# A change to a kernel

A Trainium2 kernel in raw Bass. Each change is traced through the code before it is run; then its result is given, and at the end why.

## The inputs

From the reference program:

~~~python
D_MODEL = 1024
BATCH = 1
SEQ = 2048
DEPTH = 1
DEC_BATCH = 8
DEC_SEQ = 1
PAST_LEN = 4096
PAGE_SIZE = 128
D_MIX = D_MODEL
D_ATT = D_MIX // 2
D_POOL = D_MIX - D_ATT
N_HEADS = 8
V_DIM = D_ATT // N_HEADS
NOPE_DIM = 64
ROPE_DIM = 32
QK_DIM = NOPE_DIM + ROPE_DIM
Q_LORA = 256
KV_LORA = 128
ROPE_BASE = 10000.0
POOL_WINDOWS = (2, 4, 8, 16)
N_POOL_GROUPS = len(POOL_WINDOWS)
POOL_GROUP = D_POOL // N_POOL_GROUPS
POOL_PREV = max(POOL_WINDOWS) - 1
Q_BLOCK = 128
EPS = 1e-6
SM_SCALE = QK_DIM ** -0.5
OFF_Q = 0
OFF_KV = OFF_Q + Q_LORA
OFF_KR = OFF_KV + KV_LORA
OFF_GA = OFF_KR + ROPE_DIM
OFF_U = OFF_GA + D_ATT
OFF_GP = OFF_U + D_POOL
D_IN = OFF_GP + D_POOL
kernel_name = "hymba_mla_pool_decode_step"
_drawn_inputs = setup_inputs
def setup_inputs(seed: int = 0) -> dict:
    key = jax.random.key(seed)
    ks = jax.random.split(key, 32)
    n_pages = PAST_LEN // PAGE_SIZE
    n_pool_pages = (DEC_BATCH * n_pages * 5) // 4
    f32 = jnp.float32
    nrm = lambda k, shp, s=1.0: jax.random.normal(k, shp, f32) * s
    perm = jax.random.permutation(ks[7], n_pool_pages)[: DEC_BATCH * n_pages]
    return {
        "x_prompt": nrm(ks[0], (BATCH, SEQ, D_MODEL)),
        "x_sample": nrm(ks[1], (DEC_BATCH, DEC_SEQ, D_MODEL)),
        "c_prompt": nrm(ks[2], (BATCH, D_MODEL)),
        "c_sample": nrm(ks[3], (DEC_BATCH, D_MODEL)),
        "cache_ckv": nrm(ks[4], (DEPTH, n_pool_pages, PAGE_SIZE, KV_LORA)),
        "cache_krope": nrm(ks[5], (DEPTH, n_pool_pages, PAGE_SIZE, ROPE_DIM)),
        "state_pool": nrm(ks[6], (DEPTH, DEC_BATCH, POOL_PREV, D_POOL)),
        "page_table": perm.reshape(DEC_BATCH, n_pages).astype(jnp.int32),
        "ada_w": nrm(ks[8], (DEPTH, D_MODEL, 3 * D_MODEL), D_MODEL ** -0.5),
        "ada_b": nrm(ks[9], (DEPTH, 3 * D_MODEL), 0.02),
        "norm_w": 1.0 + nrm(ks[10], (DEPTH, D_MODEL), 0.02),
        "w_in": nrm(ks[11], (DEPTH, D_MODEL, D_IN), D_MODEL ** -0.5),
        "q_norm_w": 1.0 + nrm(ks[12], (DEPTH, Q_LORA), 0.02),
        "w_uq": nrm(ks[13], (DEPTH, Q_LORA, N_HEADS, QK_DIM), Q_LORA ** -0.5),
        "kv_norm_w": 1.0 + nrm(ks[14], (DEPTH, KV_LORA), 0.02),
        "w_uk": nrm(ks[15], (DEPTH, KV_LORA, N_HEADS, NOPE_DIM), KV_LORA ** -0.5),
        "w_uv": nrm(ks[16], (DEPTH, KV_LORA, N_HEADS, V_DIM), KV_LORA ** -0.5),
        "w_pool": nrm(ks[17], (DEPTH, N_POOL_GROUPS, POOL_GROUP, POOL_GROUP), POOL_GROUP ** -0.5),
        "b_pool": nrm(ks[18], (DEPTH, N_POOL_GROUPS, POOL_GROUP), 0.01),
        "pool_scale": 1.0 + nrm(ks[19], (DEPTH, D_POOL), 0.05),
        "w_out": nrm(ks[20], (DEPTH, D_MIX, D_MODEL), D_MIX ** -0.5),
        "final_norm_w": 1.0 + nrm(ks[21], (D_MODEL,), 0.02),
    }
def setup_inputs(seed=0):
    import zlib
    import numpy as np
    out = dict(_drawn_inputs(seed))
    spreads = {}
    factors = {'cache_ckv': 7.106,
     'cache_krope': 8.0,
     'norm_w': 3.021,
     'q_norm_w': 8.0,
     'kv_norm_w': 8.075,
     'b_pool': 8.0,
     'pool_scale': 3.213,
     'final_norm_w': 7.661}
    for name, (base, spread) in spreads.items():
        noise = np.random.default_rng([zlib.crc32(name.encode()), seed]).standard_normal(out[name].shape)
        drawn = base * np.exp(spread * noise) if base else spread * noise
        out[name] = __import__('jax').numpy.asarray(drawn.astype(out[name].dtype))
    for name, factor in factors.items():
        out[name] = (out[name] * factor).astype(out[name].dtype)
    return out
~~~

## The kernel

This version passes the check below. Parts that the changes do not touch are left out, as marked.

~~~python
from contextlib import ExitStack
import numpy as np
import concourse.bass as bass
from concourse import mybir
F32 = mybir.dt.float32
F32R = mybir.dt.float32r
BF16 = mybir.dt.bfloat16
I32 = mybir.dt.int32
U32 = mybir.dt.uint32
ALU = mybir.AluOpType
ACT = mybir.ActivationFunctionType
AX = mybir.AxisListType
P = 128
D = 1024
KC = D // P
S = 2048
NB = S // P
DB = 8
NC = DB + 1
H = 8
NOPE, ROPE, VD = 64, 32, 64
QK = NOPE + ROPE
QL, KVL = 256, 128
# ... lines 24 to 28 left out
OFF_KV, OFF_KR, OFF_GA = QL, QL + KVL, QL + KVL + ROPE
DIN = OFF_GA + DATT + 2 * DPOOL
LA = OFF_GA
LB = DIN - OFF_GA
OFF_U, OFF_GP = DATT, DATT + DPOOL
EPS = 1e-6
# ... lines 35 to 42 left out
class Map:
    def __init__(self, nc, start):
        self.nc, self.at = nc, start
    def __call__(self, name, shape, dt):
        size = {F32: 4, F32R: 4, BF16: 2, I32: 4, U32: 4}[dt]
        n = int(np.prod(shape[1:])) * size
        t = self.nc.alloc_sbuf_tensor_at(name, list(shape), dt, offset=self.at)
        self.at += (n + 31) // 32 * 32
        assert self.at <= 229344, (name, self.at)
        return t
def exists(n, count):
    return not isinstance(n, int) or 0 <= n < count
def stage_semaphore(nc, sems, name):
    sems.append(nc.alloc_semaphore(name))
    return sems[-1]
def release(nc, sems):
    nc.clear_and_free_semaphores(sems)
    nc.all_engine_barrier()
def peeled(eng, count, body, tail=1):
    body(0)
    with eng.Fori(1, count - tail) as i:
        body(i)
    for i in range(count - tail, count):
        body(i)
# ... lines 67 to 70 left out
def build(nc, t, o):
    x_blocks = t["x_prompt"].rearrange("a (n p) d -> p (a n) d", p=P)
# ... lines 73 to 75 left out
    mod_d = nc.dram_tensor("mod_scratch", (NC, 3 * D), F32, kind="Internal").ap()
# ... lines 77 to 81 left out
    keep = Map(nc, BASE)
# ... lines 83 to 87 left out
    rstd = keep("rstd", [P, NB], F32)
    coef_a = keep("coef_a", [P, KC, NC], F32)
    coef_b = keep("coef_b", [P, KC, NC], F32)
    vec_t = keep("vec_t", [P, 16], F32)
    lat_t = keep("lat_t", [P, 3, S], F32)
    after_lat = keep.at
    hs = [keep("hs_hi", [P, KC, P], F32R), keep("hs_lo", [P, KC, P], F32R)]
# ... lines 95 to 101 stand in the diff
        def psum(name, shape):
# ... lines 103 to 120 stand in the diff
        junk_s = m("junk_s", [DB, D], F32)
        hs32 = m("hs32", [P, KC, DB], F32)
        ps_mod = psum("ps_mod", [P, 6, 512])
        ps_c = psum("ps_c", [P, 512])
# ... lines 125 to 139 stand in the diff
        def _(sp):
            sp.dma_start(ident[:], t["c_ident"]).then_inc(const_in, 16)
            sp.dma_start(c_sb[0:DB, :], t["c_sample"]).then_inc(c_in, 16)
            sp.dma_start(c_sb[DB:NC, :], t["c_prompt"]).then_inc(c_in, 16)
            for k in range(KC):
                if k >= NA:
                    sp.wait_ge(ada_used, k - NA + 1)
                sp.dma_start(ada[:, k % NA, :], ada_rows[:, k, :]).then_inc(ada_in[k % NA], 16)
                if k == 0:
                    sp.dma_start(vecs[0:8, :], t["norm_w"].rearrange("a (c p) -> (a c) p", p=P)).then_inc(small_in, 16)
                    sp.dma_start(vecs[8:12, :], t["b_pool"][0]).then_inc(small_in, 16)
                    sp.dma_start(vecs[12:16, :], t["pool_scale"].rearrange("a (c p) -> (a c) p", p=P)).then_inc(small_in, 16)
                    sp.dma_start(bias[:], t["ada_b"].rearrange("a n -> (a n)").partition_broadcast(NC)).then_inc(small_in, 16)
                    sp.dma_start(masks[:, 0, :], t["c_mask_q"]).then_inc(masks_in, 16)
# ... lines 154 to 184 stand in the diff
            for part in hs:
                last = pool.memset(part[:].bitcast(F32), 0.0)
            last.then_inc(hs_zero, 1)
            pool.wait_ge(const_in, 16)
            pool.tensor_copy(identb[:], ident[:])
            pool.wait_ge(masks_in, 32)
            pool.tensor_copy(mask_q[:], masks[:, 0, :])
            pool.tensor_copy(mask_k[:], masks[:, 1, :])
            pool.wait_ge(wa_hi_ready, 1)
# ... lines 194 to 209 stand in the diff
                dve.tensor_tensor(mod[:, g * 512:(g + 1) * 512], ps_mod[0:NC, g, :], bias[:, g * 512:(g + 1) * 512],
                                  ALU.add).then_inc(mod_ready, 1)
            dve.wait_ge(vec_ready, 1)
            dve.wait_ge(mod_turned, 1)
            turned = ps_c[:, 0:2 * KC * NC].rearrange("p (k c n) -> p k c n", k=2, c=KC)
            dve.tensor_copy(coef_b[:], turned[:, 0])
            dve.scalar_tensor_tensor(out=coef_a[:], in0=turned[:, 1], scalar=1.0,
                                     in1=vec_t[:, 0:KC].unsqueeze(2).broadcast_to([P, KC, NC]),
                                     op0=ALU.add, op1=ALU.mult).then_inc(coef_ready, 1)
            dve.wait_ge(coef_ready, 1)
            dve.wait_ge(xs_turned, 1)
            xs_t = ps_t[:, 64:64 + KC * DB].rearrange("p (c b) -> p c b", c=KC)
            dve.tensor_tensor(hs32[:], xs_t, coef_a[:, :, 0:DB], ALU.mult).then_inc(hs_done, 1)
            dve.wait_ge(hs_done, 1)
            dve.tensor_tensor(hs32[:], hs32[:], coef_b[:, :, 0:DB], ALU.add).then_inc(hs_done, 1)
            dve.wait_ge(hs_done, 2)
            dve.wait_ge(hs_zero, 1)
# ... lines 227 to 236 stand in the diff
            pe.wait_ge(c_in, 32)
            for k in range(KC):
                last = pe.transpose(ps_c[:, k * NC:(k + 1) * NC], c_sb[:, k * P:(k + 1) * P], ident[0:NC, 0:NC])
            last.then_inc(c_turned, 1)
# ... lines 241 to 243 left out
            for k in range(KC):
                pe.wait_ge(ada_in[k % NA], 16 * (k // NA + 1))
                for g in range(6):
                    last = pe.matmul(ps_mod[0:NC, g, :], c_act[:, k, :], ada[:, k % NA, g * 512:(g + 1) * 512],
                                     start=(k == 0), stop=(k == KC - 1))
                last.then_inc(mod_summed if k == KC - 1 else ada_used, 1)
            pe.wait_ge(xs_scaled, 1)
            pe.wait_ge(vec_ready, 1)
            for k in range(KC):
                last = pe.transpose(ps_t[:, 64 + k * DB:64 + (k + 1) * DB], xs[:, k * P:(k + 1) * P], ident[0:DB, 0:DB])
            last.then_inc(xs_turned, 1)
            pe.wait_ge(mod_ready, 4)
# ... lines 256 to 263 stand in the diff
        ctx.callback(release, nc, sems)
        def psum(name, shape):
# ... lines 266 to 278 stand in the diff
        kn_w = m("kn_w", [P, KVL], F32)
        cosk = m("cosk", [P, NB, ROPE], F32)
        sink = m("sink", [P, NB, ROPE], F32)
        zs = m("zs_a", [DB, LA], F32)
        ps_x = psum("ps_x", [P, 2, 2, 512])
# ... lines 284 to 293 stand in the diff
        lat_out = [sem("lat_out0"), sem("lat_out1")]
        wb_hi, wb_lo = sem("wb_hi_ready"), sem("wb_lo_ready")
        zs_done, zs_ready, zs_out = sem("zs_done"), sem("zs_ready"), sem("zs_out")
        NP2 = NB // 2
# ... lines 298 to 305 stand in the diff
            sp.dma_start(sink[:], t["c_rope_rows"][1]).then_inc(tab_in, 16)
            def body(i):
                for b in range(2):
                    n = 2 * i + b
                    if exists(n + 2, NB):
                        sp.wait_ge(x_turned, n + 1)
                        sp.dma_start(xt[:, b, :], x_blocks[:, ds(n + 2, 1), :]).then_inc(x_in[b], 16)
            peeled(sp, NP2, body)
            sp.wait_ge(zs_ready, 1)
            sp.dma_start(zs_d[:, 0:LA], zs[:]).then_inc(zs_out, 16)
# ... lines 316 to 324 stand in the diff
                    act.wait_ge(z_done, n - 1)
                act.activation(hb[0][:, b, :], h32[:, b, :], ACT.Copy).then_inc(h_hi, 1)
            def keep_lat(n, b):
                act.wait_ge(lat_turned, n + 1)
                act.activation(lat_t[:, :, ds(n * P, P)], ps_l[:, 0:3 * P].rearrange("p (c s) -> p c s", c=3),
                               ACT.Copy).then_inc(lat_kept, 1)
                act.dma_start(ckv_out[:, ds(n, 1), :], lat[:, b, OFF_KV:OFF_KR].unsqueeze(1)).then_inc(lat_out[b], 16)
                act.dma_start(kr_out[:, ds(n, 1), :], lat[:, b, OFF_KR:LA].unsqueeze(1)).then_inc(lat_out[b], 16)
# ... lines 333 to 342 stand in the diff
                    act.activation(junk[:, b, 0:QL], ps_z[:, b, 0:QL], ACT.Square, accum_out=stat[:, b, 0:1])
                    act.activation(junk[:, b, OFF_KV:OFF_KR], ps_z[:, b, OFF_KV:OFF_KR], ACT.Square,
                                   accum_out=stat[:, b, 1:2]).then_inc(ss_ready, 1)
                    if exists(n - 1, NB):
                        keep_lat(n - 1, 1 - b)
                    act.wait_ge(var_ready, n + 1)
# ... lines 349 to 359 stand in the diff
                act.wait_ge(lat_out[b], 16 * NB)
        @block.gpsimd
        def _(pool):
            def h_low(n, b):
                pool.wait_ge(h_hi, n + 1)
                pool.tensor_tensor(hb[1][:, b, :], h32[:, b, :], hb[0][:, b, :].bitcast(F32), ALU.subtract).then_inc(h_lo, 1)
            def body(i):
# ... lines 367 to 369 left out
                pool.wait_ge(wb_hi, i + 1)
                pool.tensor_tensor(wb[1][:, ds(i, 1), :], wraw[:].unsqueeze(1), wb[0][:, ds(i, 1), :].bitcast(F32),
                                   ALU.subtract).then_inc(wb_lo, 1)
                if exists(i + 1, KC):
                    pool.wait_ge(wb_lo, i + 1)
# ... lines 375 to 380 stand in the diff
            peeled(pool, NP2, body)
        @block.vector
        def _(dve):
            def h_values(n, b):
                dve.wait_ge(x_turned, n + 1)
                if exists(n - 2, NB):
                    dve.wait_ge(h_lo, n - 1)
                for c in range(KC):
                    last = dve.tensor_scalar(h32[:, b, c * P:(c + 1) * P], ps_x[:, b, c // 4, (c % 4) * P:(c % 4 + 1) * P],
                                             coef_a[:, c, DB:NC], coef_b[:, c, DB:NC], ALU.mult, ALU.add)
                last.then_inc(h_ready, 1)
# ... lines 392 to 399 stand in the diff
                    if exists(n - 2, NB):
                        dve.wait_ge(lat_turned, n - 1)
                        dve.wait_ge(lat_out[b], 32 * i if b == 0 else 32 * i)
                    z = ps_z[:, b, :]
                    dve.tensor_tensor(lat[:, b, OFF_KR:LA], z[:, OFF_KR:LA], cosk[:, ds(n, 1), :].squeeze(1), ALU.mult)
                    dve.tensor_tensor(rot[:, b, 0:16], z[:, OFF_KR + 16:LA], sink[:, ds(n, 1), 0:16].squeeze(1), ALU.mult)
                    dve.tensor_tensor(rot[:, b, 16:32], z[:, OFF_KR:OFF_KR + 16], sink[:, ds(n, 1), 16:32].squeeze(1),
                                      ALU.mult).then_inc(step_done, 1)
                    dve.wait_ge(step_done, 2 * n + 1)
                    dve.tensor_tensor(lat[:, b, OFF_KR:LA], lat[:, b, OFF_KR:LA], rot[:, b, :], ALU.add)
                    dve.wait_ge(sd_ready, n + 1)
                    dve.reciprocal(stat[:, b, :], stat[:, b, :]).then_inc(step_done, 1)
                    dve.wait_ge(step_done, 2 * n + 2)
                    dve.scalar_tensor_tensor(out=lat[:, b, 0:QL], in0=z[:, 0:QL], scalar=stat[:, b, 0:1], in1=qn_w[:],
                                             op0=ALU.mult, op1=ALU.mult)
                    dve.scalar_tensor_tensor(out=lat[:, b, OFF_KV:OFF_KR], in0=z[:, OFF_KV:OFF_KR], scalar=stat[:, b, 1:2],
                                             in1=kn_w[:], op0=ALU.mult, op1=ALU.mult).then_inc(lat_ready, 1)
# ... lines 417 to 423 stand in the diff
        def _(pe):
            def turn_x(n, b):
                pe.wait_ge(x_scaled, n + 1)
                if exists(n - 2, NB):
                    pe.wait_ge(h_ready, n - 1)
                for c in range(KC):
                    last = pe.transpose(ps_x[:, b, c // 4, (c % 4) * P:(c % 4 + 1) * P], xt[:, b, c * P:(c + 1) * P], ident[:])
                last.then_inc(x_turned, 1)
# ... lines 432 to 438 left out
            def body(i):
                for b in range(2):
# ... lines 441 to 443 left out
                    pe.wait_ge(h_lo, n + 1)
                    if exists(n - 2, NB):
                        pe.wait_ge(lat_ready, n - 1)
                    for c in range(KC):
                        cols = slice(c * P, (c + 1) * P)
                        last = mm3(pe, ps_z[:, b, 0:LA], [hb[0][:, b, cols], hb[1][:, b, cols]],
# ... lines 450 to 455 left out
            peeled(pe, NP2, body)
            turn_lat(NB - 1, 1)
            for c in range(KC):
                last = mm3(pe, ps_s[:, 0:LA], [hs[0][:, c, :], hs[1][:, c, :]],
# ... lines 460 to 463 left out
    with ExitStack() as ctx:
        sems = []
        ctx.callback(release, nc, sems)
        def psum(name, shape):
            return ctx.enter_context(nc.psum_tensor("mix_" + name, shape, F32))
        def sem(name):
            return stage_semaphore(nc, sems, "mix_" + name)
        m = Map(nc, after_hs)
        u_ext = m("u_ext", [P, NG, PREV + T], F32)
        win = m("win", [P, 2, 2, PREV + T], F32)
        pooled = m("pooled", [P, NG, T], F32)
# ... lines 475 to 482 stand in the diff
        w_pool = m("w_pool", [P, NG, P], F32)
        count = m("count", [P, NG, 16], F32)
        early = m("early", [P, 16], F32)
        prev = m("prev", [PREV, DPOOL], F32)
        zs_b = xt[0:DB].rearrange("p b d -> p (b d)")[:, 0:LB]
# ... lines 488 to 492 left out
        x_in = [sem("x_in0"), sem("x_in1")]
        tab_in = sem("tab_in")
        x_scaled, x_turned, h_ready, h_hi, h_lo = (
            sem("x_scaled"), sem("x_turned"), sem("h_ready"), sem("h_hi"), sem("h_lo"))
# ... lines 497 to 507 left out
        block = ctx.enter_context(nc.Block())
        @block.sync
        def _(sp):
            for b in range(2):
                sp.dma_start(xt[:, b, :], x_blocks[:, b, :]).then_inc(x_in[b], 16)
# ... lines 513 to 515 left out
            def load_x(n, b):
                sp.wait_ge(x_turned, n - 1)
                sp.dma_start(xt[:, b, :], x_blocks[:, ds(n, 1), :]).then_inc(x_in[b], 16)
            def body(s, e):
# ... lines 520 to 522 left out
                for b in range(2):
                    sp.wait_ge(a_kept, 2 * s + b + 1)
                    sp.dma_start(gate_att_blocks[:, ds(2 * s + b, 1), :], gate_a[:, b, :].unsqueeze(1)).then_inc(a_out[b], 16)
                for g in range(NG):
                    sp.wait_ge(mixed_ready, 4 * s + g + 1)
                    sp.dma_start(pool_d[g][:, ds(s * T, T)], mixed[:, g, :]).then_inc(mixed_out[g], 16)
            for b in range(2):
                load_x(2 + b, b)
            peeled(sp, HALF, lambda i: [body(2 * i + e, e) for e in range(2)])
            sp.wait_ge(zs_ready, 3)
            sp.dma_start(zs_d[:, LA:DIN], zs_b).then_inc(zs_out, 16)
# ... lines 534 to 541 left out
        def _(act):
            def scale_x(n, b):
                act.wait_ge(x_in[b], 8 * (n - b) + 16)
                act.activation(xt[:, b, :], xt[:, b, :], ACT.Copy, scale=rstd[:, ds(n, 1)]).then_inc(x_scaled, 1)
            def h_high(s, e, b):
                act.wait_ge(h_ready, 2 * s + b + 1)
                if exists(s - 2, NS):
                    act.wait_ge(a_done, 2 * (s - 1))
                act.activation(hb[0][:, e, :, b * P:(b + 1) * P], h32[:].rearrange("p (c s) -> p c s", c=KC),
                               ACT.Copy).then_inc(h_hi, 1)
            def keep_u(s, g):
                act.wait_ge(u_done, 4 * s + g + 1)
                act.wait_ge(halo_ready, 4 * s + g + 1)
                act.activation(u_ext[:, g, PREV:], ps_u[:, g % 2, 0:T], ACT.Copy)
# ... lines 556 to 558 left out
            def body(s, e):
# ... lines 560 to 564 left out
                for b in range(2):
                    if exists(s + 2, NS):
                        scale_x(2 * s + 4 + b, b)
# ... lines 568 to 572 left out
            for b in range(2):
                scale_x(b, b)
            for b in range(2):
                h_high(0, 0, b)
            for b in range(2):
                scale_x(2 + b, b)
            peeled(act, HALF, lambda i: [body(2 * i + e, e) for e in range(2)])
        @block.gpsimd
        def _(pool):
            steps = [0]
            def h_low(s, e, b):
                pool.wait_ge(h_hi, 2 * s + b + 1)
                pool.tensor_tensor(hb[1][:, e, :, b * P:(b + 1) * P], h32[:].rearrange("p (c s) -> p c s", c=KC),
                                   hb[0][:, e, :, b * P:(b + 1) * P].bitcast(F32), ALU.subtract).then_inc(h_lo, 1)
            def window(s, g, done):
# ... lines 588 to 593 left out
                for level in range(g + 1):
# ... lines 595 to 599 left out
                    last = pool.tensor_tensor(dst, src[:, PREV + T - width:PREV + T],
                                              src[:, PREV + T - width - shift:PREV + T - shift], ALU.add)
# ... lines 602 to 614 left out
            peeled(pool, HALF, lambda i: [body(2 * i + e, e) for e in range(2)])
        @block.vector
        def _(dve):
            def h_values(n):
                dve.wait_ge(x_turned, n + 1)
                if exists(n - 1, NB):
                    dve.wait_ge(h_lo, n)
                for c in range(KC):
                    last = dve.tensor_scalar(h32[:, c * P:(c + 1) * P], ps_x[:, c // 4, (c % 4) * P:(c % 4 + 1) * P],
                                             coef_a[:, c, DB:NC], coef_b[:, c, DB:NC], ALU.mult, ALU.add)
                last.then_inc(h_ready, 1)
            def pooled_values(s, g, done):
# ... lines 627 to 630 left out
                first = isinstance(s, int) and s == 0
# ... lines 632 to 643 left out
            def mix(s, g):
# ... lines 645 to 647 left out
                dve.tensor_scalar(mixed[:, g, :], ps_y[:, g % 2, 0:T], vec_t[:, 8 + g:9 + g], vec_t[:, 12 + g:13 + g],
                                  ALU.add, ALU.mult).then_inc(y_step, 1)
# ... lines 650 to 664 left out
            peeled(dve, HALF, lambda i: [body(2 * i + e, e) for e in range(2)])
# ... lines 666 to 671 left out
        def _(pe):
            def turn_x(n, b):
                pe.wait_ge(x_scaled, n + 1)
                if exists(n - 1, NB):
                    pe.wait_ge(h_ready, n)
                for c in range(KC):
                    last = pe.transpose(ps_x[:, c // 4, (c % 4) * P:(c % 4 + 1) * P], xt[:, b, c * P:(c + 1) * P], ident[:])
                last.then_inc(x_turned, 1)
            def group(s, e, g):
# ... lines 681 to 684 left out
                for off, at in ((OFF_U, 0), (OFF_GP, T)):
                    cols = slice(off + g * P, off + (g + 1) * P)
                    for c in range(KC):
                        last = mm3(pe, ps_u[:, g % 2, at:at + T], [wb[0][:, c, cols], wb[1][:, c, cols]],
                                   [hb[0][:, e, c, :], hb[1][:, e, c, :]], c == 0, c == KC - 1)
                last.then_inc(u_done, 1)
            def body(s, e):
                pe.wait_ge(h_lo, 2 * s + 2)
# ... lines 693 to 697 left out
                for b in range(2):
                    if exists(s - 1, NS):
                        pe.wait_ge(a_kept, 2 * (s - 1) + b + 1)
                    for c in range(KC):
                        cols = slice(b * P, (b + 1) * P)
                        last = mm3(pe, ps_a[:, b, :], [hb[0][:, e, c, cols], hb[1][:, e, c, cols]],
                                   [wb[0][:, c, 0:DATT], wb[1][:, c, 0:DATT]], c == 0, c == KC - 1)
# ... lines 705 to 714 left out
            peeled(pe, HALF, lambda i: [body(2 * i + e, e) for e in range(2)])
# ... lines 716 to 734 left out
        I, j = tiles[k]
# ... lines 736 to 772 left out
    with ExitStack() as ctx:
        sems = []
        ctx.callback(release, nc, sems)
        def psum(name, shape):
            return ctx.enter_context(nc.psum_tensor("att_" + name, shape, F32))
        def sem(name):
            return stage_semaphore(nc, sems, "att_" + name)
# ... lines 780 to 830 left out
        def _(sp):
# ... lines 832 to 837 left out
            def store(h, I):
                sp.wait_ge(att_ready, NGRP * h + I + 1)
                sp.dma_start(att_groups[:, I, :, ds(h, 1), :].squeeze(2), att[:, I % 2]).then_inc(att_out[I % 2], 16)
# ... lines 841 to 856 left out
        def _(act):
            def prepare(g, slot, c):
                cols = slice(c * 512, (c + 1) * 512)
                act.wait_ge(k_done, NGRP * g + c + 1)
                act.activation(kk[slot][0][0:NOPE, cols], ps_k[0:NOPE, :], ACT.Copy).then_inc(k_hi_ready, 1)
                act.wait_ge(q32_ready, NGRP * g + c + 1)
                act.activation(q[slot][0][0:QK, cols], q32[0:QK, c % 2, :], ACT.Copy).then_inc(q_hi_ready, 1)
            def keep_max(g, slot, I):
                act.wait_ge(m_turned, NGRP * g + I + 1)
                act.activation(q[slot][0][QK:QK + 1, I * 512:(I + 1) * 512], ps_k[0:1, :], ACT.Copy).then_inc(m_kept, 1)
            def weights_high(g):
# ... lines 868 to 871 left out
                act.activation(wk[0][:, 0:NOPE], wk_raw[:], ACT.Copy).then_inc(wq_hi_ready, 1)
            def exponentials(h, k):
# ... lines 874 to 880 left out
                act.activation(ph[0][:, k % 4, 0:n], ps_s[:, k % 2, 0:n], ACT.Exp, scale=SCALE).then_inc(exp_done, 1)
            def values_high(g, slot):
                if exists(g - 2, H):
                    act.wait_ge(pv_done, NT * (g - 1))
                act.activation(vh[slot][0][:, 0:NB * VW].rearrange("p (n c) -> p n c", c=VW), v[:, :, ds(g, 1), :].squeeze(2),
                               ACT.Copy).then_inc(vh_hi_ready, 1)
            def keep_out(h, I):
# ... lines 888 to 890 left out
                act.activation(ot[0:VW, :], ps_o[0:VW, I % 2, :], ACT.Copy).then_inc(ot_ready, 1)
# ... lines 892 to 910 left out
            for c in range(NGRP):
                act.activation(lat_hi[:, :, c * 512:(c + 1) * 512], lat_t[:, :, c * 512:(c + 1) * 512],
                               ACT.Copy).then_inc(lat_hi_ready, 1)
                if c == 0:
                    act.wait_ge(wv_in, 16)
                    act.activation(wv[0][:], wv_raw[:], ACT.Copy).then_inc(wv_hi_ready, 1)
            act.wait_ge(filled, 1)
            for c in range(NGRP):
                cols = slice(c * 512, (c + 1) * 512)
                act.wait_ge(kr_turned, c + 1)
                act.activation(kr_cols[NOPE:QK, cols], (ps_s if c < 2 else ps_p)[0:ROPE, c % 2, :], ACT.Copy).then_inc(kr_copied, 1)
# ... lines 922 to 927 left out
            for what, n in first:
                if what == "values":
                    act.wait_ge(v_done, n + 1)
                    act.activation(v[:, n, :, 0:VD], ps_o[:, n % 2, :].rearrange("p (h d) -> p h d", h=H),
                                   ACT.Copy).then_inc(v_kept, 1)
# ... lines 933 to 939 left out
        def _(pool):
# ... lines 941 to 955 left out
            def values_low(g, slot):
                pool.wait_ge(vh_hi_ready, g + 1)
                hi, lo = (part[:, 0:NB * VW].rearrange("p (n c) -> p n c", c=VW) for part in vh[slot])
                pool.tensor_tensor(lo, v[:, :, ds(g, 1), :].squeeze(2), hi.bitcast(F32), ALU.subtract).then_inc(vh_ready, 1)
# ... lines 960 to 996 left out
        def _(dve):
            def prepare(g, slot, c):
# ... lines 999 to 1007 left out
                dve.tensor_tensor(q32[NOPE:QK, c % 2, :], q32[NOPE:QK, c % 2, :], rot[NOPE:QK, :], ALU.add).then_inc(q32_ready, 1)
# ... lines 1009 to 1029 left out
            def finish(h, I):
                dve.wait_ge(ot_turned, NGRP * h + I + 1)
                sums = ps_o[:, I % 2, 0:GRP * VW].rearrange("p (r c) -> p r c", r=GRP)
                dve.reciprocal(rec[:, I % 2, :].unsqueeze(2), sums[:, :, VD:VW]).then_inc(rec_ready, 1)
# ... lines 1034 to 1218 left out
    with ExitStack() as ctx:
        sems = []
        ctx.callback(release, nc, sems)
        def psum(name, shape):
            return ctx.enter_context(nc.psum_tensor("smp_" + name, shape, F32))
        def sem(name):
            return stage_semaphore(nc, sems, "smp_" + name)
# ... lines 1226 to 1230 left out
        junk = ms2("s_junk", [DB, OFF_KR], F32)
# ... lines 1232 to 1263 left out
        page_step, page_ready, ss_ready, var_ready, sd_ready, rot_step, lat_ready, kr_ready, silu_ready = (
            sem("page_step"), sem("page_ready"), sem("ss_ready"), sem("var_ready"), sem("sd_ready"), sem("rot_step"),
# ... lines 1266 to 1275 left out
        def _(sp):
# ... lines 1277 to 1294 left out
            sp.dma_start(o[5].rearrange("a b s k -> (a b s) k"), lat[:, OFF_KV:OFF_KR]).then_inc(out_done, 16)
            sp.dma_start(o[6].rearrange("a b s k -> (a b s) k"), lat[:, OFF_KR:LA]).then_inc(out_done, 16)
# ... lines 1297 to 1312 left out
        def _(act):
# ... lines 1314 to 1325 left out
            act.activation(junk[:, OFF_KV:OFF_KR], z[:, OFF_KV:OFF_KR], ACT.Square, accum_out=stat[:, 1:2]).then_inc(ss_ready, 1)
            act.wait_ge(var_ready, 1)
            act.activation(stat[:], stat[:], ACT.Sqrt).then_inc(sd_ready, 1)
            act.activation(z[:, LA:LA + DATT], z[:, LA:LA + DATT], ACT.Silu)
            act.activation(z[:, LA + OFF_GP:DIN], z[:, LA + OFF_GP:DIN], ACT.Silu).then_inc(silu_ready, 1)
            for n in range(KC):
                act.wait_ge(wo_in[n % NW], 16 * (n // NW + 1))
                act.activation(wo[0][:, n, :], wo_raw[:, n % NW, :], ACT.Copy).then_inc(wo_hi_ready, 1)
# ... lines 1334 to 1337 left out
        def _(dve):
# ... lines 1339 to 1352 left out
            dve.tensor_scalar(page_x[:], ps_o[:, DB:2 * DB], quarter[:], None, ALU.add).then_inc(page_ready, 1)
            dve.wait_ge(ss_ready, 1)
            dve.tensor_scalar(stat[:, 0:1], stat[:, 0:1], 1.0 / QL, EPS, ALU.mult, ALU.add)
            dve.tensor_scalar(stat[:, 1:2], stat[:, 1:2], 1.0 / KVL, EPS, ALU.mult, ALU.add).then_inc(var_ready, 1)
# ... lines 1357 to 1359 left out
            dve.tensor_tensor(rot[:, 0, 16:32], z[:, OFF_KR:OFF_KR + 16], tab[:, 1, 16:32], ALU.mult).then_inc(rot_step, 1)
            dve.wait_ge(rot_step, 1)
            dve.tensor_tensor(lat[:, OFF_KR:LA], lat[:, OFF_KR:LA], rot[:, 0, :], ALU.add).then_inc(rot_step, 1)
            dve.wait_ge(sd_ready, 1)
            dve.reciprocal(stat[:], stat[:]).then_inc(kr_ready, 1)
# ... lines 1365 to 1382 left out
            dve.tensor_tensor(wsum[:], wsum[:], u, ALU.add).then_inc(pool_dve, 1)
# ... lines 1384 to 1415 left out
            dve.tensor_tensor(mixed[:, DATT:], ps_a[0:DB, :], rows[:, 0, :], ALU.add).then_inc(pool_dve, 1)
# ... lines 1417 to 1423 left out
            dve.tensor_tensor(mixed[:, DATT:], mixed[:, DATT:], z[:, LA + OFF_GP:DIN], ALU.mult).then_inc(pool_dve, 1)
# ... lines 1425 to 1430 left out
        def _(pe):
# ... lines 1432 to 1438 left out
            pe.transpose(ps_m[0:ROPE, 3 * DB:4 * DB], lat[:, OFF_KR:LA], ident[0:DB, 0:DB]).then_inc(setup_pe, 1)
# ... lines 1440 to 1490 left out
        at = dict(zip(names, range(stride * NI + 2, UNITS)))
# ... lines 1492 to 1494 left out
    with ExitStack() as ctx:
        sems = []
        ctx.callback(release, nc, sems)
        def psum(name, shape):
            return ctx.enter_context(nc.psum_tensor("out_" + name, shape, F32))
        def sem(name):
            return stage_semaphore(nc, sems, "out_" + name)
# ... lines 1502 to 1525 left out
        junk = m("out_junk", [P, 2, D], BF16)
# ... lines 1527 to 1535 left out
        x_in = [sem("x_in0"), sem("x_in1")]
        gated, turned, hi_ready, lo_att, lo_pool = sem("gated"), sem("turned"), sem("hi_ready"), sem("lo_att"), sem("lo_pool")
        half_done, y_sum, ss_ready, var_ready, sd_ready, r_ready, y_ready = (
            sem("half_done"), sem("y_sum"), sem("ss_ready"), sem("var_ready"), sem("sd_ready"), sem("r_ready"), sem("y_ready"))
# ... lines 1540 to 1551 left out
        def _(sp):
            def load(n, b):
                sp.dma_start(ar[b][:].unsqueeze(1), att_blocks[:, ds(n, 1), :]).then_inc(r_in[b], 16)
                sp.dma_start(ga[b][:].unsqueeze(1), gate_att_blocks[:, ds(n, 1), :]).then_inc(r_in[b], 16)
                sp.dma_start(pc[b][:], pool_cols[:, :, ds(n * P, P)]).then_inc(r_in[b], 16)
            def load_x(n, b):
                sp.dma_start(xr[b][:].unsqueeze(1), x_blocks[:, ds(n, 1), :]).then_inc(x_in[b], 16)
# ... lines 1559 to 1569 left out
            sp.dma_start(gate[:], mod_d[DB, 2 * D:].partition_broadcast(P)).then_inc(tab_in, 16)
# ... lines 1571 to 1573 left out
            sp.dma_start(gs[:], mod_d[0:DB, 2 * D:]).then_inc(gs_in, 16)
            peeled(sp, DB, body)
            sp.wait_ge(y_sum, 3 * NB - 3)
            sp.dma_start(xr[0][0:DB, :], t["x_sample"].rearrange("b s d -> (b s) d")).then_inc(x_in[0], 16)
# ... lines 1578 to 1582 left out
        def _(act):
            def high(n, b):
# ... lines 1585 to 1588 left out
                act.activation(mh[b][:, GRP:, :], pc[b][:], ACT.Copy).then_inc(hi_ready, 1)
            def squares(n, b, rows):
                act.wait_ge(y_sum, 3 * n + 3)
                act.activation(junk[0:rows, b, :], y[b][0:rows, :], ACT.Square, accum_out=stat[0:rows, b:b + 1]).then_inc(ss_ready, 1)
            def root(n, b, rows):
                act.wait_ge(var_ready, n + 1)
                act.activation(stat[0:rows, b:b + 1], stat[0:rows, b:b + 1], ACT.Sqrt).then_inc(sd_ready, 1)
            def store(n, b):
                act.wait_ge(y_ready, n + 1)
                act.dma_start(y_blocks[:, ds(n, 1), :], y[b][:].unsqueeze(1)).then_inc(y_out[b], 16)
            def keep(s, j):
# ... lines 1600 to 1602 left out
                act.activation(crt[:] if ITEMS[j][0] == "r" else ckt[:, 0, :], ps_c[:, 0, :], ACT.Copy).then_inc(piece_kept[0], 1)
            def body(i, e):
                stride, at = sample_units(i)
                for u in range(UNITS):
# ... lines 1607 to 1619 left out
                    if u == at["exp"]:
# ... lines 1621 to 1623 left out
                        act.activation(pr[e][0:1, TPP, :], pr[e][0:1, TPP, :], ACT.Exp, scale=SCALE).then_inc(exp_ready, 1)
# ... lines 1625 to 1632 left out
        def _(pool):
# ... lines 1634 to 1636 left out
            def low(n, b):
                pool.wait_ge(hi_ready, n + 1)
                pool.tensor_tensor(ml[b][:, GRP:, :], pc[b][:], mh[b][:, GRP:, :].bitcast(F32), ALU.subtract).then_inc(lo_pool, 1)
# ... lines 1640 to 1654 left out
        def _(dve):
            def low(n, b):
                dve.wait_ge(hi_ready, n + 1)
                dve.tensor_tensor(ml[b][:, 0:GRP, :], ps_t[:].rearrange("p (c s) -> p c s", c=GRP),
                                  mh[b][:, 0:GRP, :].bitcast(F32), ALU.subtract).then_inc(lo_att, 1)
# ... lines 1660 to 1665 left out
            def add_x(n, b, rows):
                dve.wait_ge(x_in[b], 8 * (n - b) + 16)
                dve.wait_ge(y_sum, 3 * n + 2)
                dve.tensor_tensor(y[b][0:rows, :], y[b][0:rows, :], xr[b][0:rows, :], ALU.add).then_inc(y_sum, 1)
            def variance(n, b, rows):
                dve.wait_ge(ss_ready, n + 1)
                dve.tensor_scalar(stat[0:rows, b:b + 1], stat[0:rows, b:b + 1], 1.0 / D, EPS, ALU.mult, ALU.add).then_inc(var_ready, 1)
            def normalise(n, b, rows):
                dve.wait_ge(sd_ready, n + 1)
                dve.reciprocal(stat[0:rows, b:b + 1], stat[0:rows, b:b + 1]).then_inc(r_ready, 1)
# ... lines 1676 to 1687 left out
            def head_maxima(s, e):
# ... lines 1689 to 1691 left out
                dve.tensor_tensor(negm[:, e:e + 1], negm[:, e:e + 1], new_col[:, ds(s, 1)], ALU.max).then_inc(negm_ready, 1)
                dve.wait_ge(negm_ready, 2 * s + 2)
                dve.tensor_scalar(diag[:, e, :], ident[0:H, 0:H], negm[:, e:e + 1], -1.0, ALU.mult, ALU.mult).then_inc(diag_ready, 1)
            def shift(s, e):
# ... lines 1696 to 1702 left out
                dve.tensor_tensor(pr[e][0:1, TPP:TPP + 1, :], new_row[:, ds(s, 1), :], negb[0:1, e, :].unsqueeze(1),
                                  ALU.add).then_inc(shifted, 1)
            def denominators(s, e):
                dve.wait_ge(exp_ready, s + 1)
                dve.tensor_reduce(dsum[:, e, :], pr[e][:, 0:TPP, :].rearrange("p t h -> p h t"), AX.X, ALU.add).then_inc(dsum_ready, 1)
            def divide(s, e):
                dve.wait_ge(pv_done, s + 1)
                dve.reciprocal(rec[:, e, :], ps_o[:, H:2 * H]).then_inc(rec_ready, 1)
# ... lines 1711 to 1713 left out
            def body(i, e):
                stride, at = sample_units(i)
                for u in range(UNITS):
# ... lines 1717 to 1744 left out
                    if u == at.get("mix"):
                        dve.wait_ge(fin_pe, 1)
                        dve.tensor_tensor(mixed[:, 0:DATT], ps_c[0:DB, 0, :], z[:, LA:LA + DATT], ALU.mult).then_inc(fin_dve, 1)
# ... lines 1748 to 1920 left out
~~~

## The check

Each version is built for the chip and then run in the instruction-level simulator with its race detector on. The run must end, and the outputs must be finite and agree with the reference within bounds. A version can fail by a data race, a semaphore race, a deadlock, NaN or inf, wrong values, a read of memory that it has not written, or a refusal by the build. The simulator fills memory that was never written with NaN and refuses most reads of bytes that still belong to an earlier tile. The race detector takes semaphore waits and drains, with what follows from them, as order. Queue order serves between TensorE's matmuls and transposes, except in the row-tile case below; on another engine it does not order a compute instruction's write after an earlier compute instruction's read, whatever the distance. It also counts as data races, when nothing orders them, two engines on one PSUM bank and 32-partition quadrant, reads included; two matmuls from different row tiles of one tiling mode into one bank and quadrant; and two Pool instructions in which different Q7 cores both read or both write the same 16 partitions, the cores being counted from each operand's start partition. A wait on an engine's compute instruction covers its earlier compute instructions. Most reads of SBUF or PSUM bytes last written under another tensor's name are refused, padding included.

## Change 1, to the kernel above

~~~diff
--- before.py
+++ after.py
@@ -95,7 +95,36 @@
     after_hs = keep.at
     m = Map(nc, after_hs)
     wa = [m("wa_hi", [P, KC, LA], F32R), m("wa_lo", [P, KC, LA], F32R)]
-    after_wa = m.at
+    wb_at = m.at
+    xt_at = Map(nc, wb_at + 2 * KC * LB * 4)
+    xt = xt_at("lat_x", [P, 2, D], F32)
+    x_stat = xt_at("x_stat", [P, 2], F32)
+    x_junk = xt_at("x_junk", [P, D], BF16)
+    after_xt = xt_at.at
+    both_sems = []
+    x_in = [stage_semaphore(nc, both_sems, "x_in0"), stage_semaphore(nc, both_sems, "x_in1")]
+    x_squared, x_var_ready, x_sd_ready, rstd_ready, x_scaled, mod_out = (
+        stage_semaphore(nc, both_sems, name)
+        for name in ("x_squared", "x_var_ready", "x_sd_ready", "rstd_ready", "x_scaled", "mod_out"))
+    def square_x(act, n, b):
+        act.wait_ge(x_in[b], 16 * (n // 2 + 1) if isinstance(n, int) else 8 * (n - b) + 16)
+        if exists(n - 2, NB):
+            act.wait_ge(rstd_ready, n - 1)
+        if exists(n - 1, NB):
+            act.wait_ge(x_squared, n)
+        act.activation(x_junk[:], xt[:, b, :], ACT.Square, accum_out=x_stat[:, b:b + 1]).then_inc(x_squared, 1)
+    def x_variance(dve, n, b):
+        dve.wait_ge(x_squared, n + 1)
+        dve.tensor_scalar(x_stat[:, b:b + 1], x_stat[:, b:b + 1], 1.0 / D, EPS, ALU.mult, ALU.add).then_inc(x_var_ready, 1)
+    def x_rms(act, n, b):
+        act.wait_ge(x_var_ready, n + 1)
+        act.activation(x_stat[:, b:b + 1], x_stat[:, b:b + 1], ACT.Sqrt).then_inc(x_sd_ready, 1)
+    def x_rstd(dve, n, b):
+        dve.wait_ge(x_sd_ready, n + 1)
+        dve.reciprocal(rstd[:, bass.ds(n, 1)], x_stat[:, b:b + 1]).then_inc(rstd_ready, 1)
+    def scale_x(act, n, b):
+        act.wait_ge(rstd_ready, n + 1)
+        act.activation(xt[:, b, :], xt[:, b, :], ACT.Copy, scale=rstd[:, bass.ds(n, 1)]).then_inc(x_scaled, 1)
     with ExitStack() as ctx:
         sems = []
         ctx.callback(release, nc, sems)
@@ -103,18 +132,19 @@
             return ctx.enter_context(nc.psum_tensor("mod_" + name, shape, F32))
         def sem(name):
             return stage_semaphore(nc, sems, "mod_" + name)
-        NX = 3
-        xt = m("mod_x", [P, NX, D], F32)
+        m = Map(nc, wb_at)
+        low, m = m, Map(nc, after_xt)
         xs = m("mod_xs", [DB, D], F32)
-        wa_raw = m("wa_raw", [P, KC, LA], F32)
+        wa_raw = low("wa_raw", [P, KC, LA], F32)
         c_sb = m("c_sb", [NC, D], F32)
         c_act = m("c_act", [P, KC, NC], F32)
         vecs = m("vecs", [16, P], F32)
         bias = m("ada_b_rows", [NC, 3 * D], F32)
-        mod = m("mod_rows", [NC, 3 * D], F32)
         NA = 5
-        ada = m("ada", [P, NA, 3 * D], F32)
-        ss = m("x_ss", [P, NB], F32)
+        ada = low("ada", [P, NA, 3 * D], F32)
+        mod_at = wb_at + 2 * KC * LB * 4 - 3 * D * 4
+        assert low.at <= mod_at
+        mod = Map(nc, mod_at)("mod_rows", [NC, 3 * D], F32)
         ss_s = m("xs_ss", [DB, 1], F32)
         rstd_s = m("xs_rstd", [DB, 1], F32)
         masks = m("masks_f32", [P, 2, P], F32)
@@ -125,15 +155,13 @@
         ps_t = psum("ps_t", [P, 512])
         const_in, masks_in, c_in, small_in, xs_in = sem("const_in"), sem("masks_in"), sem("c_in"), sem("small_in"), sem("xs_in")
         ada_in = [sem(f"ada_in{k}") for k in range(NA)]
-        x_in = [sem(f"x_in{k}") for k in range(NX)]
         wa_in = sem("wa_in")
         c_turned, c_ready, vec_turned, vec_ready = sem("c_turned"), sem("c_ready"), sem("vec_turned"), sem("vec_ready")
         ada_used, mod_summed, mod_ready, mod_turned = sem("ada_used"), sem("mod_summed"), sem("mod_ready"), sem("mod_turned")
-        x_squared, xs_squared, ss_zero, var_ready, sd_ready, rstd_ready = (
-            sem("x_squared"), sem("xs_squared"), sem("ss_zero"), sem("var_ready"), sem("sd_ready"), sem("rstd_ready"))
+        xs_squared, var_ready, sd_ready, xs_rstd_ready = sem("xs_squared"), sem("var_ready"), sem("sd_ready"), sem("xs_rstd_ready")
         wa_hi_ready, wa_lo_ready = sem("wa_hi_ready"), sem("wa_lo_ready")
-        hs_zero, xs_scaled, xs_turned, hs_done, coef_ready, mod_out = (
-            sem("hs_zero"), sem("xs_scaled"), sem("xs_turned"), sem("hs_done"), sem("coef_ready"), sem("mod_out"))
+        hs_zero, xs_scaled, xs_turned, hs_done, coef_ready = (
+            sem("hs_zero"), sem("xs_scaled"), sem("xs_turned"), sem("hs_done"), sem("coef_ready"))
         ada_rows = t["ada_w"].rearrange("a (c p) n -> p (a c) n", p=P)
         block = ctx.enter_context(nc.Block())
         @block.sync
@@ -154,31 +182,26 @@
                     sp.dma_start(masks[:, 1, :], t["c_mask_k"]).then_inc(masks_in, 16)
             sp.wait_ge(mod_ready, 6)
             sp.dma_start(mod_d, mod[:]).then_inc(mod_out, 16)
-            sp.wait_ge(mod_out, 16)
         @block.scalar
         def _(act):
             act.dma_start(xs[:], t["x_sample"].rearrange("b s d -> (b s) d")).then_inc(xs_in, 16)
             act.dma_start(wa_raw[:], w_in[:, :, 0:LA]).then_inc(wa_in, 16)
-            for n in range(NX):
+            for n in range(2):
                 act.dma_start(xt[:, n, :], x_blocks[:, n, :]).then_inc(x_in[n], 16)
             act.wait_ge(c_turned, 1)
             act.activation(c_act[:].rearrange("p c n -> p (c n)"), ps_c[:, 0:KC * NC], ACT.Silu).then_inc(c_ready, 1)
-            act.wait_ge(ss_zero, 1)
             act.wait_ge(xs_in, 16)
             act.activation(junk_s[:], xs[:], ACT.Square, accum_out=ss_s[:]).then_inc(xs_squared, 1)
             act.wait_ge(var_ready, 1)
             act.activation(ss_s[:], ss_s[:], ACT.Sqrt).then_inc(sd_ready, 1)
             act.wait_ge(wa_in, 16)
             act.activation(wa[0][:], wa_raw[:], ACT.Copy).then_inc(wa_hi_ready, 1)
-            for n in range(NB):
-                act.wait_ge(x_in[n % NX], 16 * (n // NX + 1))
-                act.activation(xt[:, n % NX, :], xt[:, n % NX, :], ACT.Square,
-                               accum_out=ss[:, n:n + 1]).then_inc(x_squared, 1)
-                if n >= 1 and n - 1 + NX < NB:
-                    act.wait_ge(x_squared, n)
-                    act.dma_start(xt[:, (n - 1) % NX, :], x_blocks[:, n - 1 + NX, :]).then_inc(x_in[(n - 1) % NX], 16)
-            act.wait_ge(var_ready, 2)
-            act.activation(ss[:], ss[:], ACT.Sqrt).then_inc(sd_ready, 1)
+            for n in range(2):
+                square_x(act, n, n)
+            for n in range(2):
+                x_rms(act, n, n)
+            for n in range(2):
+                scale_x(act, n, n)
         @block.gpsimd
         def _(pool):
             pool.memset(ones[:], 1.0)
@@ -194,16 +217,18 @@
             pool.tensor_tensor(wa[1][:], wa_raw[:], wa[0][:].bitcast(F32), ALU.subtract).then_inc(wa_lo_ready, 1)
         @block.vector
         def _(dve):
-            dve.memset(ss[:], 0.0)
-            dve.memset(ss_s[:], 0.0).then_inc(ss_zero, 1)
             dve.wait_ge(vec_turned, 1)
             dve.tensor_copy(vec_t[:], ps_t[:, 0:16]).then_inc(vec_ready, 1)
             dve.wait_ge(xs_squared, 1)
             dve.tensor_scalar(ss_s[:], ss_s[:], 1.0 / D, EPS, ALU.mult, ALU.add).then_inc(var_ready, 1)
             dve.wait_ge(sd_ready, 1)
-            dve.reciprocal(rstd_s[:], ss_s[:]).then_inc(rstd_ready, 1)
-            dve.wait_ge(rstd_ready, 1)
+            dve.reciprocal(rstd_s[:], ss_s[:]).then_inc(xs_rstd_ready, 1)
+            dve.wait_ge(xs_rstd_ready, 1)
             dve.tensor_scalar(xs[:], xs[:], rstd_s[:], None, ALU.mult).then_inc(xs_scaled, 1)
+            for n in range(2):
+                x_variance(dve, n, n)
+            for n in range(2):
+                x_rstd(dve, n, n)
             dve.wait_ge(small_in, 64)
             dve.wait_ge(mod_summed, 1)
             for g in range(6):
@@ -227,10 +252,6 @@
             dve.tensor_copy(hs[0][:, :, 0:DB], hs32[:]).then_inc(hs_done, 1)
             dve.wait_ge(hs_done, 3)
             dve.tensor_tensor(hs[1][:, :, 0:DB], hs32[:], hs[0][:, :, 0:DB].bitcast(F32), ALU.subtract).then_inc(hs_done, 1)
-            dve.wait_ge(x_squared, NB)
-            dve.tensor_scalar(ss[:], ss[:], 1.0 / D, EPS, ALU.mult, ALU.add).then_inc(var_ready, 1)
-            dve.wait_ge(sd_ready, 2)
-            dve.reciprocal(rstd[:], ss[:]).then_inc(rstd_ready, 1)
         @block.tensor
         def _(pe):
             pe.wait_ge(const_in, 16)
@@ -256,8 +277,8 @@
             for k in range(2 * KC):
                 last = pe.transpose(ps_c[:, k * NC:(k + 1) * NC], mod[:, k * P:(k + 1) * P], ident[0:NC, 0:NC])
             last.then_inc(mod_turned, 1)
-    wb_at = Map(nc, after_wa)
-    wb = [wb_at("wb_hi", [P, KC, LB], F32R), wb_at("wb_lo", [P, KC, LB], F32R)]
+    wb_map = Map(nc, wb_at)
+    wb = [wb_map("wb_hi", [P, KC, LB], F32R), wb_map("wb_lo", [P, KC, LB], F32R)]
     ds = bass.ds
     with ExitStack() as ctx:
         sems = []
@@ -266,13 +287,13 @@
             return ctx.enter_context(nc.psum_tensor("lat_" + name, shape, F32))
         def sem(name):
             return stage_semaphore(nc, sems, "lat_" + name)
-        m = Map(nc, wb_at.at)
-        xt = m("lat_x", [P, 2, D], F32)
+        ctx.callback(release, nc, both_sems)
+        m = Map(nc, after_xt)
         h32 = m("lat_h32", [P, 2, D], F32)
         hb = [m("lat_h_hi", [P, 2, D], F32R), m("lat_h_lo", [P, 2, D], F32R)]
         wraw = m("lat_wraw", [P, LB], F32)
         lat = m("lat_rows", [P, 2, LA], F32)
-        junk = m("lat_junk", [P, 2, OFF_KR], BF16)
+        junk = x_junk[:, 0:2 * OFF_KR].rearrange("p (b k) -> p b k", b=2)
         stat = m("lat_stat", [P, 2, 2], F32)
         rot = m("lat_rot", [P, 2, ROPE], F32)
         qn_w = m("qn_w", [P, QL], F32)
@@ -284,10 +305,9 @@
         ps_z = psum("ps_z", [P, 2, 512])
         ps_l = psum("ps_l", [P, 512])
         ps_s = psum("ps_s", [P, 512])
-        x_in = [sem("x_in0"), sem("x_in1")]
         tab_in, wb_in = sem("tab_in"), sem("wb_in")
-        x_scaled, x_turned, h_ready, h_hi, h_lo = (
-            sem("x_scaled"), sem("x_turned"), sem("h_ready"), sem("h_hi"), sem("h_lo"))
+        x_turned, h_ready, h_hi, h_lo = (
+            sem("x_turned"), sem("h_ready"), sem("h_hi"), sem("h_lo"))
         z_done, ss_ready, var_ready, sd_ready, step_done = (
             sem("z_done"), sem("ss_ready"), sem("var_ready"), sem("sd_ready"), sem("step_done"))
         lat_ready, lat_turned, lat_kept = sem("lat_ready"), sem("lat_turned"), sem("lat_kept")
@@ -298,8 +318,6 @@
         block = ctx.enter_context(nc.Block())
         @block.sync
         def _(sp):
-            for b in range(2):
-                sp.dma_start(xt[:, b, :], x_blocks[:, b, :]).then_inc(x_in[b], 16)
             sp.dma_start(qn_w[:], t["q_norm_w"].rearrange("a n -> (a n)").partition_broadcast(P)).then_inc(tab_in, 16)
             sp.dma_start(kn_w[:], t["kv_norm_w"].rearrange("a n -> (a n)").partition_broadcast(P)).then_inc(tab_in, 16)
             sp.dma_start(cosk[:], t["c_rope_rows"][0]).then_inc(tab_in, 16)
@@ -316,9 +334,6 @@
             sp.wait_ge(zs_out, 16)
         @block.scalar
         def _(act):
-            def scale_x(n, b):
-                act.wait_ge(x_in[b], 16 * (n // 2 + 1) if isinstance(n, int) else 8 * (n - b) + 16)
-                act.activation(xt[:, b, :], xt[:, b, :], ACT.Copy, scale=rstd[:, ds(n, 1)]).then_inc(x_scaled, 1)
             def h_high(n, b):
                 act.wait_ge(h_ready, n + 1)
                 if exists(n - 2, NB):
@@ -333,10 +348,15 @@
             def body(i):
                 for b in range(2):
                     n = 2 * i + b
+                    if exists(n - 1, NB) and exists(n + 3, NB):
+                        act.wait_ge(ss_ready, n)
                     if exists(n + 3, NB):
-                        scale_x(n + 3, 1 - b)
+                        square_x(act, n + 3, 1 - b)
                     if exists(n + 2, NB):
                         h_high(n + 2, b)
+                    if exists(n + 3, NB):
+                        x_rms(act, n + 3, 1 - b)
+                        scale_x(act, n + 3, 1 - b)
                     act.wait_ge(z_done, n + 1)
                     if exists(n - 2, NB):
                         act.wait_ge(var_ready, n - 1)
@@ -349,11 +369,11 @@
                     act.activation(stat[:, b, :], stat[:, b, :], ACT.Sqrt).then_inc(sd_ready, 1)
                 act.wait_ge(wb_in, 16 * i + 16)
                 act.activation(wb[0][:, ds(i, 1), :], wraw[:].unsqueeze(1), ACT.Copy).then_inc(wb_hi, 1)
-            scale_x(0, 0)
-            scale_x(1, 1)
             h_high(0, 0)
             h_high(1, 1)
-            scale_x(2, 0)
+            square_x(act, 2, 0)
+            x_rms(act, 2, 0)
+            scale_x(act, 2, 0)
             peeled(act, NP2, body, tail=2)
             keep_lat(NB - 1, 1)
             for b in range(2):
@@ -375,6 +395,7 @@
                     load_weights(i + 1)
             def load_weights(i):
                 pool.dma_start(wraw[:].unsqueeze(1), w_in[:, ds(i, 1), LA:DIN]).then_inc(wb_in, 16)
+            pool.wait_ge(mod_out, 16)
             load_weights(0)
             h_low(0, 0)
             h_low(1, 1)
@@ -392,8 +413,12 @@
             def body(i):
                 for b in range(2):
                     n = 2 * i + b
+                    if exists(n + 3, NB):
+                        x_variance(dve, n + 3, 1 - b)
                     if exists(n + 2, NB):
                         h_values(n + 2, b)
+                    if exists(n + 3, NB):
+                        x_rstd(dve, n + 3, 1 - b)
                     dve.wait_ge(ss_ready, n + 1)
                     dve.tensor_scalar(stat[:, b, 0:1], stat[:, b, 0:1], 1.0 / QL, EPS, ALU.mult, ALU.add)
                     dve.tensor_scalar(stat[:, b, 1:2], stat[:, b, 1:2], 1.0 / KVL, EPS, ALU.mult, ALU.add).then_inc(var_ready, 1)
@@ -417,7 +442,9 @@
             dve.wait_ge(tab_in, 64)
             h_values(0, 0)
             h_values(1, 1)
-            peeled(dve, NP2, body)
+            x_variance(dve, 2, 0)
+            x_rstd(dve, 2, 0)
+            peeled(dve, NP2, body, tail=2)
             dve.wait_ge(zs_done, 1)
             dve.tensor_copy(zs[:], ps_s[0:DB, 0:LA]).then_inc(zs_ready, 1)
         @block.tensor
@@ -475,8 +502,8 @@
         gate_p = m("gate_p", [P, NG, T], F32)
         mixed = m("mixed", [P, NG, T], F32)
         gate_a = m("gate_a", [P, 2, DATT], F32)
-        assert m.at <= after_wa
-        m = Map(nc, wb_at.at)
+        assert m.at <= wb_at
+        m = Map(nc, wb_map.at)
         hb = [m("mix_h_hi", [P, 2, KC, T], F32R), m("mix_h_lo", [P, 2, KC, T], F32R)]
         xt = m("mix_x", [P, 2, D], F32)
         h32 = m("mix_h32", [P, D], F32)
~~~

### Trace

1. The hunks in diff order.
- Layout: `after_wa` becomes `wb_at`. `xt` ("lat_x"), `x_stat` and `x_junk` sit above the future `wb`. Eight semaphores go into `both_sems`. Five x helpers are defined.
- Modulation tiles: `wa_raw`, `ada` and `mod` go into the `wb` bytes, the rest from `after_xt`. `ss` and the third x slot are gone.
- Modulation semaphores: `ss_zero` goes, `rstd_ready` becomes `xs_rstd_ready`, and `x_squared` and `mod_out` are shared.
- SP: the end wait on `mod_out` is removed.
- ACT: two x blocks are squared, rooted and scaled. DVE: the memsets are removed, x variance and rstd are added, and the tail over 16 blocks is removed.
- Latent stage: `both_sems` is released here and `junk` is a view of `x_junk`. The SP loads of blocks 0 and 1 are gone. ACT and DVE compute rstd for n+3. Pool waits on `mod_out`. DVE peels two trips.
- Mix stage: renamed map references only.

2. Bytes. LA=416, LB=1536. One `wb` half is 8·1536·4=49152, both 98304. From `wb_at`: `wa_raw` 13312 and `ada` 61440 end at 74752, while `mod_at` is 98304−12288=86016. The assert holds and the three are disjoint. `xt` 8192, `x_stat` 32 and `x_junk` 2048 end at 108576. The remaining modulation tiles start there, so "lat_x" keeps its own bytes and its name into the next stage.

3. Space. From `after_xt` the latent tiles are h32 8192, hb 16384, wraw 6144, lat 3328, stat 32, rot 256, qn_w 1024, kn_w 512, cosk 2048, sink 2048, zs 1664: 41632. Over `wb_at` this is 150208. It was 149664 before (junk 1536 counted), so growth is 544 bytes. The printed keep tiles are 33472 and `wa` 26624, giving 210304 with 19040 left under 229344 for `BASE` and the unseen keep lines. Those are left out. With the 16384-byte scratch the Trainium skill's SBUF page describes, about 2656 bytes would remain for them. The total cannot be formed exactly, so a small space risk stays.

4. Does the `mod` store race with the next stage? `mod` overlies offset 36864 of `wb_lo`, its rows k=6 and 7. They are written only by Pool's `wb[1][:, ds(i, 1), :]`, after `pool.wait_ge(mod_out, 16)`. ACT writes `wb_hi`, which lies below 49152. `mod_out` is not among the semaphores cleared at the modulation release. The DRAM scratch is read in later stages, after Pool's wait and the barriers of `release`. Closed.

5. Are the removed memsets needed? If `accum_out` added to old contents, `x_stat` and `ss_s` would hold NaN. The latent code reuses `stat[:, b, 0:1]` after a reciprocal has overwritten it, with no memset between blocks, and its results pass. The output is therefore overwritten. Closed by that reuse.

6. Modulation order. ACT: `square_x(0)` needs x_in0≥16; `square_x(1)` needs x_in1≥16 and x_squared≥1. DVE reaches `x_variance(0)`, `x_variance(1)` after `xs_scaled`, on x_squared 1 and 2. `x_rms` waits x_var_ready 1, 2; `x_rstd` waits x_sd_ready 1, 2; `scale_x` waits rstd_ready 1, 2. The in-place scale follows the Square's read through x_squared, x_var_ready, x_sd_ready and rstd_ready. DVE waits on `mod_summed` only afterwards, and PE's sums need nothing from this chain. No cycle.

7. x load counts. Blocks 0 and 1 give each x_in 16. SP then loads n+2 into slot b after x_turned≥n+1. `square_x(2,0)` waits 16·2=32. For n=2i, b=0 the helper gets block 2i+3 and slot 1: 8·(2i+2)+16=16i+32, the (i+2)th load. For b=1, block 2i+4 and slot 0: 16i+48, the (i+3)th load. At i=5, b=1 the block is 14, count 128. The last trips: i=6, b=0 gives block 15 and b=1 gives 16, skipped by `exists`. With `tail=2` on ACT and DVE, i=6 and 7 are integers, so the skip works on both. Rstd blocks are 0,1 then 2 then 3..15: all 16 are written once.

8. `x_stat` columns. Square n waits rstd_ready≥n−1, so the reciprocal of n−2 has finished reading that column. At block 3 that is ≥2, blocks 0 and 1 done. Variance, root and reciprocal each wait on their predecessor's count n+1. The columns are separate bytes. Closed.

9. Does the shared `x_junk` give a write-write race on ACT? The view takes 768 of 1024 elements, as two 384-element halves. Before `square_x(n+3)`, `act.wait_ge(ss_ready, n)` covers the latent Squares through block n−1. At n=0 there are none. Afterwards `x_rms(n+3)` waits x_var_ready≥n+4, which DVE raises after x_squared≥n+4, so the latent Squares of block n follow the wide write. Consecutive x Squares are ordered by `wait_ge(x_squared, n)`. For n=13..15 there is no wide write; same-half writes are ordered by `var_ready, n - 1`. Closed.

10. Deadlock, since scaling now follows `h_high`. PE's transpose calls in its body are left out. PE peels one trip, so i=6, b=1 (n=13) runs with a register; n+3 would be block 16, which bounds the look-ahead at n+2.
- n=0: ACT has scaled block 2 (x_scaled 3). `square_x(3)` needs x_in1≥32, i.e. x_turned 2.
- DVE: `x_variance(3)`, then `h_values(2)` on x_turned 3 and h_lo 1. PE can turn block 2 and sum block 0.
- ACT `h_high(2)` needs h_ready 3 and z_done 1, both reachable. Then `x_rms(3)`, DVE `x_rstd(3)`, `scale_x(3)`.
- n=6: `h_high(8)` needs z_done 7 and h_ready 9; PE turns block 8 with x_scaled 9, given at the end of ACT's n=5. Nothing in it waits on block 9's scale.
- n=15: no look-ahead remains.
Pool's wait on `mod_out` depends only on an already issued DMA. Its weight step waits wb_hi i+1, after ACT's h_high of both b. No cycle is found.

11. Slot reuse. SP's load over `xt` follows x_turned, which follows x_scaled, so ACT's reads and writes and PE's reads are covered. In the latent Block, `xt`, `x_in` and `x_scaled` are no longer rebound, so the helpers reach the shared ones; the mix stage rebinds `xt`, `x_in` and `x_scaled` later only.

12. Releases. Every x_in increment is waited by a Square and `mod_out` by Pool before the latent Block ends, and the `both_sems` callback runs after Block exit. No clear meets an open increment. The mix assert and `wb_map.at` have the old values.

13. Weighing. The riskiest new access is the `mod` store still reading bytes of `wb_lo` in the next stage, closed by `pool.wait_ge(mod_out, 16)`; next is `x_junk`, closed by `act.wait_ge(ss_ready, n)` and `x_rms`. The residue is the unseen base of the space sum and PE's unseen lines. The forecast is a pass.

Verdict before the run: it passes the check (chance of passing: 88 in 100).

### Result

The version passed the check.

## Why change 1 passed

A near version failed with a data race:

~~~text
RaceCondition: Single-core race (core 0)
WRITE(lat_wraw_315) without proper synchronization with prior op READ(mod_rows_72) that updates mod_out to 16, but this WRITE only waited on mod_out >= 0. Both are SDMA packets (numbered per (queue, engine) ring, over the whole run, in the order their producers registered them): prior is packets on HWDGE queue of SP (qSPDynamicHW) engines 0,1,2,3,4,5,6,7,8 (#17 on engine 0); current is packets on SWDGE queue 0 (qPoolDynamic) engines 0,1,2,3,4,5,6,7,8,9,10,11,12,13,14,15 (#0 on engine 0): different DMA queues, and nothing but a waited semaphore orders packets across queues. Remedy: wait the ear [cut]
[cut]
~~~

From that version to this one:

~~~diff
--- before.py
+++ after.py
@@ -141,8 +141,9 @@
         vecs = m("vecs", [16, P], F32)
         bias = m("ada_b_rows", [NC, 3 * D], F32)
-        mod = m("mod_rows", [NC, 3 * D], F32)
         NA = 5
         ada = low("ada", [P, NA, 3 * D], F32)
-        assert low.at <= xt_at.at - 4 * D
+        mod_at = wb_at + 2 * KC * LB * 4 - 3 * D * 4
+        assert low.at <= mod_at
+        mod = Map(nc, mod_at)("mod_rows", [NC, 3 * D], F32)
         ss_s = m("xs_ss", [DB, 1], F32)
         rstd_s = m("xs_rstd", [DB, 1], F32)
@@ -331,5 +332,4 @@
             sp.wait_ge(zs_ready, 1)
             sp.dma_start(zs_d[:, 0:LA], zs[:]).then_inc(zs_out, 16)
-            sp.wait_ge(mod_out, 16)
             sp.wait_ge(zs_out, 16)
         @block.scalar
@@ -396,4 +396,5 @@
             def load_weights(i):
                 pool.dma_start(wraw[:].unsqueeze(1), w_in[:, ds(i, 1), LA:DIN]).then_inc(wb_in, 16)
+            pool.wait_ge(mod_out, 16)
             load_weights(0)
             h_low(0, 0)
~~~

The easiest place to break was the store `sp.dma_start(mod_d, mod[:])`. The change removes the modulation stage's end wait on `mod_out`, so the store may still be reading `mod` when the latent stage starts.

In the near version `mod` came from the map at `after_xt`: 4096+4096+288+512+12288 = 21280 bytes in, ending at 33568. `lat_wraw` fills 24576 to 30720 from the same base. The only wait on `mod_out` stood at the end of SP's latent queue, which does not hold Pool back. The message names that pair: WRITE `lat_wraw` on Pool's queue against READ `mod_rows`, with the write waiting on "mod_out >= 0".

This version places `mod` at `mod_at`, byte 36864 of `wb_lo`, which is its rows 6 and 7. It puts `pool.wait_ge(mod_out, 16)` before `load_weights(0)`. Pool is the only writer of `wb[1]`, so the wait orders every later write to those bytes; `wraw` no longer overlaps `mod`.

The deciding rule is in the message (only a waited semaphore orders packets across queues). The Trainium skill's DMA page agrees: the full increment means the data has landed. The new wait alone would likely have cured the near version (not run).

The trace in hindsight. The forecast was right. Step 4 decided it: it put `mod` at offset 36864 of `wb_lo`, named Pool as the only writer there and quoted the wait. One detail of step 10 is false: block 8 is not scaled at the end of ACT's n=5, because `scale_x(act, n + 3, 1 - b)` stands before `act.wait_ge(z_done, n + 1)` in that pass. The count of 9 therefore comes earlier than stated, and the conclusion stands. Recounted: 74752 against 86016, 108576, 41632, 150208, the growth of 544 and the wait counts of step 7 all hold. Steps 3 and 10 rested on left-out lines (`BASE`, unseen keep tiles, PE's `turn_x` calls), and step 5 on an inference that `accum_out` overwrites. The result settles the space and deadlock doubts for the build and simulator, and shows that dropping the memsets brought no NaN there; it does not settle accumulator behaviour on the chip.

To carry over. When a stage's end wait on a DMA store on SP's queue is removed, find every tile of the next stage that overlaps the store's source, and check that the engine writing those bytes, or issuing DMAs into them on another queue, first waits on the store's semaphore, itself or through a chain of waits that starts from such a wait; a late wait on another engine's queue does not protect them.
